# A change to a kernel

A Trainium2 kernel in Tile for eight cores. Each change is traced through the code before it is run; then its result is given, and at the end why.

## The inputs

From the reference program:

~~~python
D_MODEL = 1024
BATCH = 1
SEQ = 256
DEPTH = 2
CHUNK = 64
EPS = 1e-6
HG_HEADS = 4
HG_DK = 128
HG_DV = 128
HG_WIDTH = HG_HEADS * HG_DV
SW_HEADS = 8
KV_HEADS = 2
GROUP = SW_HEADS // KV_HEADS
HEAD_DIM = 64
SW_WIDTH = SW_HEADS * HEAD_DIM
KV_WIDTH = KV_HEADS * HEAD_DIM
WINDOW = 128
W_CHUNKS = WINDOW // CHUNK
IN_WIDTH = 4 * HG_WIDTH + SW_WIDTH + 2 * KV_WIDTH + 2 * D_MODEL
D_FF = 3584
N_EXPERTS = 8
TOP_K = 2
N_DENSE = (DEPTH + 1) // 2
N_MOE = DEPTH // 2
PLE_DIM = 256
kernel_name = "hybrid_hgrn2_swa_moe_trunk"
_drawn_inputs = setup_float32
def setup_float32(seed: int = 0) -> dict:
    key = jax.random.key(0)
    ks = jax.random.split(key, 24)
    f32 = jnp.float32
    def nrm(k, shape, fan_in):
        return jax.random.normal(k, shape, f32) * fan_in ** -0.5
    def gain(k, shape):
        return 1.0 + 0.02 * jax.random.normal(k, shape, f32)
    return {
        "x": jax.random.normal(ks[0], (BATCH, SEQ, D_MODEL), f32),
        "p": jax.random.normal(ks[1], (DEPTH, BATCH, SEQ, PLE_DIM), f32),
        "lb_logits": jax.random.normal(ks[2], (DEPTH, HG_WIDTH), f32),
        "g_mix": gain(ks[3], (DEPTH, D_MODEL)),
        "w_in": nrm(ks[4], (DEPTH, D_MODEL, IN_WIDTH), D_MODEL),
        "q_norm": gain(ks[5], (DEPTH, HEAD_DIM)),
        "k_norm": gain(ks[6], (DEPTH, HEAD_DIM)),
        "sinks": 0.5 * jax.random.normal(ks[7], (DEPTH, SW_HEADS), f32),
        "hgrn_norm": gain(ks[8], (DEPTH, HG_WIDTH)),
        "w_pa": nrm(ks[9], (DEPTH, HG_WIDTH, D_MODEL), HG_WIDTH),
        "w_pb": nrm(ks[10], (DEPTH, SW_WIDTH, D_MODEL), SW_WIDTH),
        "w_o": nrm(ks[11], (DEPTH, D_MODEL, D_MODEL), D_MODEL),
        "g_ffn": gain(ks[12], (DEPTH, D_MODEL)),
        "w_dense_gate": nrm(ks[13], (N_DENSE, D_MODEL, D_FF), D_MODEL),
        "w_dense_up": nrm(ks[14], (N_DENSE, D_MODEL, D_FF), D_MODEL),
        "w_dense_down": nrm(ks[15], (N_DENSE, D_FF, D_MODEL), D_FF),
        "w_router": nrm(ks[16], (N_MOE, D_MODEL, N_EXPERTS), D_MODEL),
        "w_moe_gate": nrm(ks[17], (N_MOE, N_EXPERTS, D_MODEL, D_FF), D_MODEL),
        "w_moe_up": nrm(ks[18], (N_MOE, N_EXPERTS, D_MODEL, D_FF), D_MODEL),
        "w_moe_down": nrm(ks[19], (N_MOE, N_EXPERTS, D_FF, D_MODEL), D_FF),
        "g_ple": gain(ks[20], (DEPTH, D_MODEL)),
        "w_ple_gate": nrm(ks[21], (DEPTH, D_MODEL, D_MODEL), D_MODEL),
        "w_ple_up": nrm(ks[22], (DEPTH, PLE_DIM, D_MODEL), PLE_DIM),
    }
def setup_float32(seed=0):
    import zlib
    import numpy as np
    out = dict(_drawn_inputs(seed))
    spreads = {}
    factors = {'q_norm': 6.389, 'k_norm': 3.697, 'sinks': 8.0, 'g_ple': 8.0}
    for name, (base, spread) in spreads.items():
        noise = np.random.default_rng([zlib.crc32(name.encode()), seed]).standard_normal(out[name].shape)
        drawn = base * np.exp(spread * noise) if base else spread * noise
        out[name] = __import__('jax').numpy.asarray(drawn.astype(out[name].dtype))
    for name, factor in factors.items():
        out[name] = (out[name] * factor).astype(out[name].dtype)
    return out
def setup_inputs():
    return {k: jnp.asarray(v).astype(jnp.bfloat16) for k, v in setup_float32(0).items()}
~~~

## The kernel

This version passes the check below. Parts that the changes do not touch are left out, as marked.

~~~python
import numpy as np
from concourse import mybir
import concourse.bass as bass
A = mybir.AluOpType
AF = mybir.ActivationFunctionType
AX = mybir.AxisListType
BF = mybir.dt.bfloat16
F16 = mybir.dt.float16
F32 = mybir.dt.float32
G8 = [list(range(8))]
ALL = ("core_a", "core_b", "hbm")
HEAD = ("core_a", "core_b")
EPS = 1e-6
CAP = 88
MORE = (256 - CAP + 1) // 2
RING = 27
DEPTH_Q = 6
NSEM = 18
def input_shard_spec():
    return {
        "lb_logits": (None, HEAD),
        "sinks": (None, ALL),
# ... lines 23 to 59 left out
def kernel(tc, ins, outs):
    nc = tc.nc
    V, S, P, T, Y = nc.vector, nc.scalar, nc.gpsimd, nc.tensor, nc.sync
# ... lines 63 to 67 left out
    with ExitStack() as es:
# ... lines 69 to 73 left out
        tmp = es.enter_context(tc.sbuf_pool(name="tmp", bufs=1))
        psp = es.enter_context(tc.psum_pool(name="psp", bufs=8))
        def ps(dt=F32):
            return psp.tile([128, 512 if dt == F32 else 1024], dt, tag="ps", name="ps")
# ... lines 78 to 80 left out
        SYNC = mybir.DependencyInfo(mybir.DependencyClass.Sync, mybir.DependencyReason.DATA)
        def ins_of(i):
            return getattr(i, "ins", i)
        def load(out, in_):
            inst = ins_of(Y.dma_start(out=out, in_=in_))
            if hold[0] is not None:
                tc.add_manual_dep(inst, hold[0].name, SYNC, reason="gate")
            elif len(paced) >= DEPTH_Q:
                tc.add_manual_dep(inst, paced[-DEPTH_Q].name, SYNC, reason="pace")
            paced.append(inst)
            return inst
        def later(t, fn):
            pending.append((t, fn))
        def stream(gate, us):
            hold[0] = ins_of(gate)
            while pending and us > 0:
                t, fn = pending.pop(0)
                fn()
                us -= t
        NOSYNC = mybir.DependencyInfo(mybir.DependencyClass.NoSync, mybir.DependencyReason.DATA)
        bank_last = {}
        def after(i, prev):
            tc.add_manual_dep(ins_of(i), ins_of(prev).name, NOSYNC, reason="order")
            return i
        def in_bank_order(out, i):
            prev = bank_last.get(out.tensor.name)
            if prev is not None:
                after(i, prev)
            bank_last[out.tensor.name] = i
            return i
        def mm(out, lhsT, rhs, start, stop):
            return in_bank_order(out, T.matmul(out, lhsT, rhs, start=start, stop=stop))
        def tr(out, in_, ident):
            return in_bank_order(out, T.transpose(out, in_, ident))
        def chunk():
            return ring.tile([128, 2048], BF, tag="ring", name="ring")
        xt = gat.tile([128, 2, 1024], BF, tag="part", name="xt")
# ... lines 118 to 120 left out
        misc = cst.tile([128, 512], F16, name="misc")
        S.dma_start(out=misc[:], in_=nc.inline_tensor(misc_np, name="misc_c")[:])
        grow = cst.tile([16, 128], BF, name="grow")
        S.dma_start(out=grow[:], in_=ins["g_mix"][:, :].rearrange("l (k f) -> (l k) f", f=128))
        grow2 = cst.tile([8, 128], BF, name="grow2")
        crev, tri, ones16, id16 = (misc[:, i * 128:(i + 1) * 128] for i in range(4))
        idf = cst.tile([128, 128], F32, name="idf")
        idb = cst.tile([128, 128], BF, name="idb")
        idbi = V.tensor_copy(idb[:], id16)
        onesb = cst.tile([128, 1], BF, name="onesb")
        V.memset(onesb[:], 1.0)
        mhalf = cst.tile([128, 4], F32, name="mhalf")
        V.memset(mhalf[:], -0.5)
        halves = cst.tile([128, 2], F32, name="halves")
        V.memset(halves[:, 0:1], 0.0)
        V.memset(halves[:, 1:2], 1.0)
        epsc = cst.tile([128, 1], F32, name="epsc")
        V.memset(epsc[:], EPS)
        wz = cst.tile([128, 512], F16, name="wz")
        V.memset(wz[:], 0.0)
        dummy = cst.tile([128, 1], F32, name="dummy")
        S.activation(dummy[:], epsc[:], AF.Softplus)
        flag = cst.tile([128, 1], F32, name="flag")
        V.tensor_copy(flag[:], halves[:, bass.ds(half, 1)])
        lbr = cst.tile([128, 2, 128], BF, name="lbr")
        W = [dict(), dict()]
# ... lines 147 to 149 left out
            def sec(nm, width):
                c = chunk()
                d["_" + nm] = c[:, 0:8 * width].rearrange("p (k f) -> p k f", k=8)
                d[nm] = c[:].rearrange("p (k s f) -> p k s f", k=8, s=2) if width == 256 else d["_" + nm]
            def put(nm, a, b, reg, off):
                load(d["_" + nm][:, :, a:b], w[:, :, bass.ds(reg + off, b - a)])
# ... lines 156 to 169 left out
        def load_small(l):
            d = W[l]
            pap = ins["w_pa"][l].rearrange("(k p) f -> p k f", p=128)
            pbp = ins["w_pb"][l].rearrange("(k p) f -> p k f", p=64)
            wop = ins["w_o"][l].rearrange("(k p) f -> p k f", p=128)
            def new(nm, n):
                d[nm] = wsm.tile([128, n, 128], BF, tag=nm, name=f"{nm}{l}")
            return [lambda: (new("pa", 4), load(d["pa"][:], pap)),
                    lambda: (new("pb", 8), load(d["pb"][0:64], pbp)),
                    lambda: (new("wo", 8), load(d["wo"][:], wop))]
        def load_ple(l):
            d = W[l]
            def new(nm, shape):
                d[nm] = wsm.tile([128] + shape, BF, tag=nm, name=f"{nm}{l}")
            return [lambda: (new("p", [2, 256]), load(d["p"][:], ins["p"][l, 0].rearrange("(t p) f -> p t f", p=128))),
                    lambda: (new("pu", [2, 128]), load(d["pu"][:], ins["w_ple_up"][l].rearrange("(k p) f -> p k f", p=128))),
                    lambda: (new("pg", [8, 128]), load(d["pg"][:], ins["w_ple_gate"][l].rearrange("(k p) f -> p k f", p=128)))]
        cmat = cst.tile([128, 1024], F16, name="cmat")
        mask = cst.tile([128, 1024], F16, name="mask")
        qkg_b = cst.tile([128, 2, 2, 64], BF, name="qkg_b")
        snk_b = cst.tile([128, 2, 1], BF, name="snk_b")
        wr_b = cst.tile([128, 8], BF, name="wr_b")
        def load_consts():
            load(cmat[:], nc.inline_tensor(c_np, name="cmat_c")[:])
        def load_consts2():
            load(mask[:], nc.inline_tensor(m_np, name="mask_c")[:])
        for i, nm in enumerate(("g_ffn", "g_ple", "hgrn_norm", "lb_logits")):
            P.dma_start(out=grow2[2 * i:2 * i + 2, :], in_=ins[nm][:, :])
        P.dma_start(out=snk_b[:], in_=ins["sinks"][:, :].partition_broadcast(128))
        P.dma_start(out=wr_b[:], in_=ins["w_router"][0])
        def load_tiny(prev, pool_prev):
            after(S.dma_start(out=qkg_b[:, :, 0, :], in_=ins["q_norm"][:, :].partition_broadcast(128)), prev)
            after(S.dma_start(out=qkg_b[:, :, 1, :], in_=ins["k_norm"][:, :].partition_broadcast(128)), prev)
            after(P.dma_start(out=lbr[:], in_=ins["lb_logits"][:, :].partition_broadcast(128)), pool_prev)
        for fn in load_win(0, load_consts, load_consts2):
            fn()
# ... lines 206 to 209 left out
        def load_ff(nm, tl, i):
            src = ins[nm][0].rearrange("(k p) f -> p k f", p=128)
            load(tl[i][:, 0:1792].rearrange("p (k f) -> p k f", k=4), src[:, 4 * i:4 * i + 4, :])
        def load_fd(i):
            load(fd[i][0:112, :].rearrange("p (k f) -> p k f", k=2),
                 ins["w_dense_down"][0].rearrange("(k p) f -> p k f", p=112)[:, 2 * i:2 * i + 2, :])
# ... lines 216 to 230 left out
        def moe_chunk(lst, src, kk):
            c = chunk()
            load(c[:].rearrange("p (k f) -> p k f", k=kk), src)
            lst.append(c)
# ... lines 235 to 242 left out
        xb = [cst.tile([128, 2048], F16, name=f"xb{i}") for i in range(3)]
        sgs = [cst.tile([128, 8, 2], F32, name=f"sgs{i}") for i in range(4)]
        sgm = cst.tile([128, 8, 18], F32, name="sgm")
# ... lines 246 to 248 left out
        def next_buf():
            turn[0] += 1
            return xb[(turn[0] - 1) % 3][:].rearrange("p (r f) -> p r f", r=8)
        def send(out, in_, pat="R p f -> S p R f", a2a=False):
            r = free_sems.pop(0)
            inc = cc.remote_dma_broadcast_einops(out, in_, remote_sem=r, **({"rearrange": pat} if a2a else {"repeat": pat}))
            cc.wait_inc(r, inc, acquire=[out])
        def keep_warm(dep, n, prev=None):
            wps = ps()
            for _ in range(n):
                i = mm(wps[:], dep, wz[:], start=True, stop=True)
                if prev is not None:
                    after(i, prev)
        keep_warm(wz[:, 0:128], 6)
        gcol = cst.tile([128, 24], F32, name="gcol")
        lnlb = cst.tile([128, 128], F32, name="lnlb")
        qkg = cst.tile([128, 2, 2, 64], F32, name="qkg")
        snk = cst.tile([128, 2], F32, name="snk")
        wr = cst.tile([128, 8], F32, name="wr")
        ssq = act.tile([128, 2], F32, name="ssq0")
        sqk = tmp.tile([128, 1024], F16, tag="Dq", name="sqk", bufs=1)
        for tt in range(2):
            sqi = S.activation(sqk[:], xt[:, tt, :], AF.Square, accum_out=ssq[:, tt:tt + 1])
        pow_last = [None]
        def rstd_of(ssq_ap, n, width, nm):
            r2 = act.tile([128, 4], F32, tag="rt" + nm, name="rt" + nm)
            pow_last[0] = P.tensor_tensor(r2[:, 0:width], ssq_ap, mhalf[:, 0:width], A.pow)
            return ssq_ap, r2
        def token_diag(rt):
            dg = tmp.tile([128, 2, 128], F16, tag="dg", name="dg")
            for tt in range(2):
                V.tensor_scalar(dg[:, tt, :], id16, rt[:, tt:tt + 1], 32.0, A.mult, A.mult)
            return dg
        def token_bcast(dg):
            bp = ps()
            mm(bp[:, 0:256], ones16, dg[:].rearrange("p t f -> p (t f)"), start=True, stop=True)
            return bp
        def to_rb(bp, prev=None):
            rb = tmp.tile([128, 256], F32, tag="rb", name="rb")
            i = V.tensor_copy(rb[:], bp[:, 0:256])
            if prev is not None:
                after(i, prev)
            return rb
        gcol2 = cst.tile([128, 8], F32, name="gcol2")
        gfh = cst.tile([128, 2], F32, name="gfh")
        gmix1 = cst.tile([128, 1], F32, name="gmix1")
        kab = cst.tile([128, 2, 2], F32, name="kab")
        ghalf = cst.tile([128, 2], F32, name="ghalf")
        def qk_consts(prev):
            for l in range(2):
                after(V.tensor_scalar(qkg[:, l, 0, :], qkg_b[:, l, 0, :], 0.125, None, A.mult), prev)
                after(V.tensor_copy(qkg[:, l, 1, :], qkg_b[:, l, 1, :]), prev)
            after(V.tensor_copy(snk[:], snk_b[:, :, 0]), prev)
            after(V.tensor_copy(idf[:], id16), prev)
        def gain_consts(prev, pe_prev):
            gps2 = ps(BF)
            after(tr(gps2[:, 0:8], grow2[:, :], idb[0:8, 0:8]), pe_prev)
            after(V.tensor_copy(gcol2[:], gps2[:, 0:8]), prev)
            V.tensor_scalar(ghalf[:], gcol2[:, 4:6], -0.5 * 128 ** 0.5, None, A.mult)
            V.tensor_scalar(gfh[:], gcol2[:, 0:2], 0.5, None, A.mult)
            after(V.tensor_copy(gmix1[:], gcol[:, bass.ds(pid + 8, 1)]), prev)
            after(V.tensor_copy(wr[:], wr_b[:]), prev)
        xsl = tmp.tile([128, 2, 128], BF, tag="xsl", name="xsl")
        hT = gat.tile([128, 8, 256], F16, tag="hT", name="hT")
# ... lines 313 to 315 left out
        for tt in range(2):
            for k in range(8):
                i = tr(xps[k // 2][:, k % 2 * 256 + tt * 128:k % 2 * 256 + tt * 128 + 128], xt[:, tt, k * 128:(k + 1) * 128], idb[:])
                if prev is not None:
                    after(i, prev)
                prev = i
            if tt == 0:
                prev = after(tr(gps[:, 0:16], grow[:, :], idb[0:16, 0:16]), prev)
        gci = V.tensor_copy(gcol[:, 0:16], gps[:, 0:16])
        for k in range(8):
            src = xps[k // 2][:, k % 2 * 256:k % 2 * 256 + 256]
            if k // 2 == 3:
                S.activation(hT[:, k, :], src, AF.Copy, scale=gcol[:, k:k + 1])
            else:
                V.tensor_scalar(hT[:, k, :], src, gcol[:, k:k + 1], None, A.mult)
        V.tensor_scalar(ssq[:], ssq[:], 1024 * EPS, None, A.add)
        V.memset(kab[:, 0, 0:1], -0.5)
        V.memset(kab[:, 0, 1:2], 0.5)
        ms, rt = rstd_of(ssq[:], 1024, 2, "x")
        load_tiny(sqi, pow_last[0])
        scl = (ms, rt, token_diag(rt))
        V.tensor_copy(xsl[:], xt[:, :, bass.ds(pid * 128, 128)])
        pt = ps(BF)
        for tt in range(2):
            lt = after(tr(pt[:, tt * 128:(tt + 1) * 128], xsl[:, tt, :], idb[:]), prev)
        keep_warm(wz[:, 0:128], 3, lt)
        xs = act.tile([128, 256], F32, tag="xr", name="xs0", bufs=3)
        V.tensor_copy(xs[:], pt[:, 0:256])
        def ple_up(l):
# ... lines 345 to 348 left out
            pT = tmp.tile([128, 512], BF, tag="pT", name="pT")
# ... lines 350 to 357 left out
                        mm(pp[:, tt * 128:(tt + 1) * 128], pT[:, kk * 256 + tt * 128:kk * 256 + tt * 128 + 128], W[l]["pu"][:, kk, :], start=kk == 0, stop=kk == 1)
            pu = act.tile([128, 256], F32, tag="pu", name=f"pu{l}")
            V.tensor_scalar(pu[:], pp[:, 0:256], 0.5, None, A.mult)
            return pu
        st_done = [None]
        def stats_payload(x_sl, width, nm, hxf=None, xs_=1.0):
            sq = tmp.tile([128, 256], BF, tag="sq", name="sq")
            sqi = S.activation(sq[:], x_sl, AF.Square, scale=xs_)
            if nm == "mix1":
                after(S.activation(lnlb[:], lnlb[:], AF.Softplus), sqi)
            sp = ps()
            for tt in range(2):
                mm(sp[:, tt * width:tt * width + 1], sq[:, tt * 128:(tt + 1) * 128], onesb[:, 0:1], start=True, stop=True)
                if width > 1:
                    mm(sp[:, tt * width + 1:tt * width + 9], hxf[:, tt * 128:(tt + 1) * 128], wr[:], start=True, stop=True)
            st = act.tile([128, 2 * width], F32, name="st" + nm)
            if width == 1:
                st_done[0] = V.tensor_scalar(st[:], sp[:, 0:2], 128 * EPS, None, A.add)
            else:
                stv, spv = (a.rearrange("p (t c) -> p t c", t=2) for a in (st[:], sp[:, 0:2 * width]))
                V.tensor_scalar(stv[:, :, 0:1], spv[:, :, 0:1], 128 * EPS, None, A.add)
                st_done[0] = V.tensor_copy(stv[:, :, 1:], spv[:, :, 1:])
            return st
        def norm_gather(x_sl, gc, nm, nload, nwarm=8, data_first=False, xs_=1.0, diag=True):
            pay = act.tile([128, 256], F16, tag="pay", name="pay" + nm, bufs=4)
            done = V.tensor_scalar(pay[:], x_sl, gc, None, A.mult)
            hg = next_buf()
            sg = sgs.pop(0)
            if data_first:
                send(hg, pay[:])
            st = stats_payload(x_sl, 1, nm, xs_=xs_)
            send(sg[:], st[:])
            if not data_first:
                send(hg, pay[:])
            stream(st_done[0], nload)
            keep_warm(pay[:, 0:128], nwarm)
            s2 = act.tile([128, 2], F32, name="s2" + nm)
            V.tensor_reduce(s2[:], sg[:].rearrange("p r c -> p c r"), AX.X, A.add)
            ms, rt = rstd_of(s2[:], 1024, 2, "x")
            return hg, (ms, rt, token_diag(rt) if diag else None)
        def mixer(l, hT, scl, nl, hl):
            w = W[l]
            ms, rt, dg = scl
            nrt = tmp.tile([128, 5], F32, tag="nrt", name="nrt")
            rown = nrt[:, 2:3]
            V.tensor_copy(rown, rt[:, bass.ds(half, 1)])
            V.tensor_scalar(nrt[:, 0:1], rown, -32.0, None, A.mult)
            V.tensor_scalar(nrt[:, 1:2], rt[:, 0:1], -32.0, None, A.mult)
            V.tensor_scalar(nrt[:, 3:5], rt[:, 0:2], 32.0, None, A.mult)
            hown = gat.tile([128, 8, 128], F16, tag="hown", name="hown")
            V.tensor_copy(hown[:, 0:4, :], hT[:, 0:4, bass.ds(half * 128, 128)])
            V.tensor_copy(hown[:, 4:8, :], hT[:, 4:8, bass.ds(half * 128, 128)])
            fiw = w["fi"].rearrange("p k s f -> p k (s f)")
            fps = ps()
            for k in range(8):
                mm(fps[:, 0:256], hown[:, k, :], fiw[:, k, :], start=k == 0, stop=k == 7)
            for k in range(8):
                mm(fps[:, 256:512], hT[:, k, 0:128], fiw[:, k, :], start=k == 0, stop=k == 7)
            fv = fps[:].rearrange("p (t s f) -> p t s f", t=2, s=2)
            bp = token_bcast(dg)
            qps = ps()
            for i, (src, s) in enumerate((("fi", 0), ("qg", 0), ("qg", 1))):
                for k in range(8):
                    qpl = mm(qps[:, i * 128:(i + 1) * 128], w[src][:, k, s, :], hown[:, k, :], start=k == 0, stop=k == 7)
            rbo = tmp.tile([128, 128], F32, tag="rbo", name="rbo")
            rboi = V.tensor_copy(rbo[:], bp[:, bass.ds(half * 128, 128)])
            lf = tmp.tile([128, 2, 128], F16, tag="lf", name="lf")
            iv = tmp.tile([128, 2, 128], F16, tag="iv", name="iv")
            if l == 0:
                for t in range(2):
                    sl = S.activation(lf[:, t, :], fv[:, t, 0, :], AF.Softplus, scale=nrt[:, t:t + 1])
            else:
                zb = tmp.tile([128, 2, 128], F32, tag="zb", name="zb")
                l1 = tmp.tile([128, 2, 128], F32, tag="l1", name="l1")
                for t in range(2):
                    V.scalar_tensor_tensor(zb[:, t, :], fv[:, t, 0, :], nrt[:, t:t + 1], lnlb[:], A.mult, A.subtract)
                    S.activation(l1[:, t, :], fv[:, t, 0, :], AF.Softplus, scale=nrt[:, t:t + 1])
                for t in range(2):
                    sl = S.activation(zb[:, t, :], zb[:, t, :], AF.Softplus)
                    V.tensor_tensor(lf[:, t, :], l1[:, t, :], zb[:, t, :], A.subtract)
            D = tmp.tile([128, 8, 128], F16, tag="D", name="D", bufs=1)
            eps_ = []
            for b in range(2):
                ep = ps()
                epl = after(mm(ep[:], lf[:, 0, :], cmat[:, b * 512:(b + 1) * 512], start=True, stop=True), qpl)
                eps_.append(ep)
            zq = tmp.tile([128, 3, 128], F32, tag="zq", name="zq")
            zqi = V.tensor_tensor(zq[:], qps[:, 0:384].rearrange("p (a f) -> p a f", a=3), rbo[:].unsqueeze(1).broadcast_to([128, 3, 128]), A.mult)
            if l == 0:
                qk_consts(zqi)
                gain_consts(zqi, epl)
            th = tmp.tile([128, 3, 128], F32, tag="sg", name="sg", bufs=1)
            tht = after(S.activation(th[:], zq[:], AF.Tanh, scale=0.5), sl)
            for b in range(2):
                tht = after(S.activation(D[:, b * 4:b * 4 + 4, :].rearrange("p a f -> p (a f)"), eps_[b][:], AF.Exp, scale=-1.0), tht)
            sps = ps()
            for tt in range(2):
                for k in range(8):
                    spl_ = after(mm(sps[:, tt * 192:tt * 192 + 192], hT[:, k, tt * 128:(tt + 1) * 128], w["sw"][:, k, :], start=k == 0, stop=k == 7), epl)
            qk = sps[:, 0:384].rearrange("p (t c) -> p t c", t=2)[:, :, 0:128]
            sq2 = tmp.tile([128, 2, 128], F32, tag="sq2", name="sq2")
            after(S.activation(sq2[:], qk, AF.Square), tht)
            gp = ps()
            gate_mm = lambda sl: [mm(gp[:, s * 256:(s + 1) * 256], w["gt"][:, k, s, :], hT[:, k, :], start=k == 0, stop=k == 7) for s in sl for k in range(8)]
            ss = tmp.tile([128, 2, 2], F32, tag="ss", name="ss")
            V.tensor_reduce(ss[:].rearrange("p s t -> p t s"), sq2[:].rearrange("p t (s d) -> p t s d", s=2), AX.X, A.add)
            ev = tmp.tile([128, 2, 2], F32, tag="ev", name="ev")
            V.tensor_scalar(ev[:], ms[:, 0:2].unsqueeze(1).broadcast_to([128, 2, 2]), EPS / 1024, None, A.mult)
            V.scalar_tensor_tensor(ev[:], ss[:], 1.0 / 64, ev[:], A.mult, A.add)
            rq = tmp.tile([128, 2, 2], F32, tag="rq", name="rq")
            for s in (1, 0):
                P.tensor_tensor(rq[:, s, :], ev[:, s, :], mhalf[:, 0:2], A.pow)
            for t in range(2):
                S.activation(iv[:, t, :], fv[:, t, 1, :], AF.Copy, scale=nrt[:, t:t + 1])
            qn = tmp.tile([128, 2, 2, 64], F32, tag="qn", name="qn")
            for tt in range(2):
                V.tensor_tensor(qn[:, 0, tt, :], qk[:, tt, 0:64], qkg[:, l, 0, :], A.mult)
            for tt in range(2):
                V.scalar_tensor_tensor(qn[:, 1, tt, :], qk[:, tt, 64:128], rq[:, 1, tt:tt + 1], qkg[:, l, 1, :], A.mult, A.mult)
            gate_mm([0])
            tp = ps()
            for s in range(2):
                for tt in range(2):
                    tr(tp[0:64, s * 256 + tt * 128:s * 256 + tt * 128 + 128], qn[:, s, tt, :], idf[:])
            kk = tmp.tile([128, 128], F16, tag="kk", name="kk")
            V.tensor_scalar(kk[:], th[:, 0, :], kab[:, l, 0:1], kab[:, l, 1:2], A.mult, A.add)
            q = tmp.tile([128, 128], F16, tag="q", name="q")
            V.scalar_tensor_tensor(q[:], th[:, 1, :], 1.0, zq[:, 1, :], A.add, A.mult)
            qkT = tmp.tile([64, 512], F32, tag="qkT", name="qkT", bufs=1)
            S.activation(qkT[:, 0:256], tp[0:64, 0:256], AF.Copy)
            S.activation(qkT[:, 256:512], tp[0:64, 256:512], AF.Copy)
            sc = ps()
            scv = sc[:, 0:256].rearrange("p (j c) -> p j c", j=2)
            V.memset(scv[0:64, 0, 64:128], -1e30)
            Dq = tmp.tile([128, 8, 128], F16, tag="Dq", name="Dq", bufs=1)
            Dk = tmp.tile([128, 7, 128], F16, tag="Dk", name="Dk", bufs=1)
            Sm = tmp.tile([128, 1024], F16, tag="Sm", name="Sm", bufs=1)
            op = ps()
            dq_last = [None]
            def levels(b):
                nk = 4 - b
                V.tensor_tensor(Dk[:, 4 * b:4 * b + nk, :], D[:, 4 * b:4 * b + nk, :], kk[:].unsqueeze(1).broadcast_to([128, nk, 128]), A.mult)
                dq_last[0] = V.tensor_tensor(Dq[:, 4 * b:4 * b + 4, :], D[:, 4 * b:4 * b + 4, :], q[:].unsqueeze(1).broadcast_to([128, 4, 128]), A.mult)
                sp = ps()
                for i in range(4):
                    lv = b * 4 + i
                    if lv < 7:
                        mm(sp[:, i * 128:(i + 1) * 128], Dk[:, lv, :], Dq[:, lv, :], start=True, stop=True)
                    else:
                        mm(sp[:, i * 128:(i + 1) * 128], kk[:], q[:], start=True, stop=True)
                return sp
            def masked(b, sp):
                V.tensor_tensor(Sm[:, b * 512:(b + 1) * 512], sp[:], mask[:, b * 512:(b + 1) * 512], A.mult)
                for i in range(4):
                    mm(op[:, 0:128], Sm[:, (4 * b + i) * 128:(4 * b + i + 1) * 128], iv[:, 0, :], start=b + i == 0, stop=False)
            sp0 = levels(0)
            for n in range(4):
                b = 64 * (n % 2)
                if n == 0:
                    mm(scv[0:64, 0, 0:64], qkT[:, 0:64], qkT[:, 256:320], start=True, stop=True)
                elif n == 2:
                    for i in range(2):
                        mm(scv[0:64, 1, i * 64:i * 64 + 64], qkT[:, 128:192], qkT[:, 384 - i * 64:448 - i * 64], start=True, stop=True)
                else:
                    ws = 64 * (n - 1)
                    mm(scv[64:128, n // 2, :], qkT[:, n * 64:n * 64 + 64], qkT[:, 256 + ws:256 + ws + 128], start=True, stop=True)
            sp1 = levels(1)
            masked(0, sp0)
            mx = tmp.tile([128, 10], F32, tag="mx", name="mx")
            V.tensor_reduce(mx[:, 0:2], scv, AX.X, A.max)
            V.tensor_tensor(mx[:, 8:10], mx[:, 0:2], rq[:, 0, :], A.mult)
            V.tensor_scalar(mx[:, 2:4], mx[:, 8:10], snk[:, l:l + 1], -1.0, A.max, A.mult)
            pr = tmp.tile([128, 2, 128], F16, tag="pr", name="pr")
            for j in range(2):
                S.activation(pr[:, j, :], scv[:, j, :], AF.Exp, bias=mx[:, 2 + j:3 + j], scale=rq[:, 0, j:j + 1], accum_out=mx[:, 4 + j:5 + j])
            S.activation(mx[:, 6:8], mx[:, 2:4], AF.Exp, bias=snk[:, l:l + 1])
            masked(1, sp1)
            rp = ps()
            mm(rp[:, 0:128], crev, lf[:, 1, :], start=True, stop=True)
            kd = tmp.tile([128, 128], F32, tag="kd", name="kd")
            S.activation(kd[:], rp[:, 0:128], AF.Exp, scale=-1.0)
            kp = tmp.tile([128, 128], F32, tag="kp", name="kp")
            S.activation(kp[:], lf[:, 1, :], AF.Exp, scale=-1.0)
            V.tensor_scalar(kp[:], kp[:], -0.5, 0.5, A.mult, A.add)
            kd2 = tmp.tile([128, 128], F16, tag="kd2", name="kd2")
            V.scalar_tensor_tensor(kd2[:], kd[:], flag[:, 0:1], kp[:], A.mult, A.mult)
            spl = mm(rp[:, 128:256], kd2[:], iv[:, 1, :], start=True, stop=True)
            st = tmp.tile([128, 128], F16, tag="st", name="st")
            V.tensor_copy(st[:], rp[:, 128:256])
            mm(op[:, 0:128], Dq[:, 7, :], st[:], start=False, stop=True)
            V.tensor_tensor(mx[:, 4:6], mx[:, 4:6], mx[:, 6:8], A.add)
            V.reciprocal(mx[:, 0:2], mx[:, 4:6])
            for j in range(2):
                V.tensor_scalar(pr[:, j, :], pr[:, j, :], mx[:, j:j + 1], None, A.mult)
            pps = ps(F16)
            for j in range(2):
                tr(pps[:, j * 128:(j + 1) * 128], pr[:, j, :], id16)
            v3 = tmp.tile([128, 3, 64], F16, tag="v3", name="v3")
            for t in range(2):
                S.activation(v3[:, 2 * t, :], sps[:, t * 192 + 128:t * 192 + 192], AF.Copy, scale=nrt[:, 3 + t:4 + t])
            V.tensor_copy(v3[0:64, 1, :], v3[0:64, 2, :])
            V.tensor_copy(v3[64:128, 1, :], v3[64:128, 0, :])
            pT = tmp.tile([128, 256], F16, tag="prT", name="prT")
            S.activation(pT[:], pps[:, 0:256], AF.Copy)
            pay = act.tile([128, 256], F16, tag="pay", name=f"ypay{l}", bufs=4)
            sq = tmp.tile([128, 128], F32, tag="osq", name="osq")
            so = tmp.tile([128, 2], F32, tag="so", name="so")
            S.activation(sq[:], op[:, 0:128], AF.Square, accum_out=so[:, 0:1])
            o16 = tmp.tile([128, 128], F16, tag="o16", name="o16")
            V.tensor_copy(o16[:], op[:, 0:128])
            ro = tmp.tile([128, 1], F32, tag="ro", name="ro")
            V.tensor_scalar(so[:, 1:2], so[:, 0:1], 128 * EPS, None, A.add)
            P.tensor_tensor(ro[:], so[:, 1:2], mhalf[:, 0:1], A.pow)
            gs = tmp.tile([128, 128], F32, tag="gs", name="gs")
            gsi = V.scalar_tensor_tensor(gs[:], th[:, 2, :], 1.0, zq[:, 2, :], A.add, A.mult)
# ... lines 573 to 578 left out
            dgo = tmp.tile([128, 128], F16, tag="dgo", name="dgo")
# ... lines 580 to 584 left out
            stream(done, nl[0])
            after(P.tensor_copy(w["pb"][64:128], w["pb"][0:64]), dgm)
            for i in gate_mm([1]):
                gl = after(i, dgm)
            keep_warm(wz[:, 0:128], 3, gl)
            rb = to_rb(bp, done)
            gt = tmp.tile([128, 2, 256], F32, tag="gt", name="gt", bufs=1)
# ... lines 592 to 603 left out
            m1 = tmp.tile([128, 256], F32, tag="m1", name="m1")
            V.scalar_tensor_tensor(m1[:], gt[:, 0, :], 1.0, pap[:, 0:256], A.add, A.mult)
            m2 = tmp.tile([128, 256], F32, tag="m2", name="m2")
# ... lines 607 to 609 left out
            mp = act.tile([128, 256], F16, tag="pay", name=f"mpay{l}", bufs=4)
# ... lines 611 to 620 left out
            return wp[:, 0:256]
        def split16(x_sl, f, nm):
            hl = tmp.tile([128, 2, 256], F16, tag="hl", name="hl" + nm)
            V.tensor_scalar(hl[:, 0, :], x_sl, f, None, A.mult)
            V.scalar_tensor_tensor(hl[:, 1, :], x_sl, f, hl[:, 0, :], A.mult, A.subtract)
            return hl
        def add_split(out, hl):
            for i in range(2):
                mm(out, id16, hl[:, i, :], start=i == 0, stop=False)
        def reduce_scatter(part, done, hl, nload, l=None, nwarm=4):
            rx = next_buf()
            send(rx, part[:], "R p S f -> S p R f", a2a=True)
            stream(done, nload)
            pu = None if l is None else ple_up(l)
            keep_warm(part[:, 0, 0:128], nwarm)
            rp = ps()
            add_split(rp[:, 0:256], hl)
            for r in range(8):
                mm(rp[:, 0:256], id16, rx[:, r, :], start=False, stop=r == 7)
            return rp[:, 0:256], pu
        def keep(x_ps, f, nm):
            x = act.tile([128, 256], F32, tag="xr", name="x" + nm, bufs=3)
            V.tensor_scalar(x[:], x_ps, f, None, A.mult)
            return x
        def ple(l, x_ps, pu, nload):
            hT, (_, _, dg) = norm_gather(x_ps, gcol2[:, 2 + l:3 + l], f"ple{l}", nload, nwarm=7)
            x_sl = keep(x_ps, 1.0, f"2_{l}")
            rb = to_rb(token_bcast(dg))
            pp = ps()
            for k in range(8):
                mm(pp[:, 0:256], W[l]["pg"][:, k, :], hT[:, k, :], start=k == 0, stop=k == 7)
            th = tmp.tile([128, 256], F32, tag="th", name="th")
            V.tensor_tensor(th[:], pp[:, 0:256], rb[:], A.mult)
            S.activation(th[:], th[:], AF.Tanh, scale=0.5)
            V.scalar_tensor_tensor(th[:], th[:], 1.0, pu[:], A.add, A.mult)
            xn = act.tile([128, 256], F32, tag="xr", name=f"xn{l}", bufs=3)
            V.tensor_tensor(xn[:], x_sl[:], th[:], A.add)
            return xn
        def ple_out(l, x_ps, pu):
            hT, (_, rt, _) = norm_gather(x_ps, gcol2[:, 2 + l:3 + l], f"ple{l}", 99, nwarm=7, diag=False)
            x_sl = keep(x_ps, 1.0, f"2_{l}")
            xp = ps()
            for tt in range(2):
                tr(xp[:, tt * 128:(tt + 1) * 128], x_sl[:, tt * 128:(tt + 1) * 128], idf[:])
            xT = tmp.tile([128, 2, 128], F32, tag="xT", name="xT")
            V.tensor_copy(xT[:].rearrange("p t f -> p (t f)"), xp[:, 0:256])
            rh = tmp.tile([128, 2], F32, tag="rh", name="rh")
            V.tensor_scalar(rh[:], rt[:, 0:2], 16.0, None, A.mult)
            opay = act.tile([128, 2, 128], BF, name="opay")
            th = tmp.tile([128, 2, 128], F32, tag="th", name="th")
            for tt in range(2):
                pp = ps()
                for k in range(8):
                    mm(pp[:, 0:128], hT[:, k, tt * 128:(tt + 1) * 128], W[l]["pg"][:, k, :], start=k == 0, stop=k == 7)
                S.activation(th[:, tt, :], pp[:, 0:128], AF.Tanh, scale=rh[:, tt:tt + 1])
                V.scalar_tensor_tensor(th[:, tt, :], th[:, tt, :], 1.0, pu[:, tt * 128:(tt + 1) * 128], A.add, A.mult)
                V.tensor_tensor(opay[:, tt, :], xT[:, tt, :], th[:, tt, :], A.add)
            return opay
        wp = mixer(0, hT, scl, (2.9, 3.2), split16(xs[:], 2.0, "a0"))
        hT, (_, _, dg) = norm_gather(wp, gfh[:, 0:1], "ffn0", 14, nwarm=5, data_first=True, xs_=0.5)
        x1 = keep(wp, 0.5, "1_0")
        hl = split16(x1[:], 1.0, "b0")
        av = tmp.tile([128, 4, 256], F16, tag="Sm", name="av", bufs=1)
        for m in range(4):
            pgu = ps()
            for s, tl in enumerate((fg, fu)):
                for k in range(8):
                    wv = tl[k // 4][:, 0:1792].rearrange("p (k f) -> p k f", k=4)
                    mm(pgu[0:112, s * 256:(s + 1) * 256], wv[:, k % 4, m * 112:m * 112 + 112], hT[:, k, :], start=k == 0, stop=k == 7)
            if m == 0:
                rb = to_rb(token_bcast(dg))
            th = tmp.tile([128, 256], F32, tag="fth", name="fth")
            gu = tmp.tile([128, 2, 256], F32, tag=("D", "Dq")[m % 2], name="gu", bufs=1)
            V.tensor_tensor(gu[0:112], pgu[0:112, :].rearrange("p (s f) -> p s f", s=2), rb[0:112, :].unsqueeze(1).broadcast_to([112, 2, 256]), A.mult)
            S.activation(th[0:112, :], gu[0:112, 0, :], AF.Tanh, scale=0.5)
            z = tmp.tile([128, 256], F32, tag="fz", name="fz")
            P.tensor_tensor(z[0:112, :], gu[0:112, 0, :], gu[0:112, 1, :], A.mult)
            V.tensor_scalar(th[0:112, :], th[0:112, :], 0.5, 0.5, A.mult, A.add)
            V.tensor_tensor(av[0:112, m, :], th[0:112, :], z[0:112, :], A.mult)
        part = gat.tile([128, 8, 256], F16, tag="part", name="part")
        for d in range(0, 8, 2):
            dp = ps()
            for dd in range(2):
                for m in range(4):
                    wv = fd[m // 2][0:112, :].rearrange("p (k f) -> p k f", k=2)
                    mm(dp[:, dd * 256:(dd + 1) * 256], wv[:, m % 2, (d + dd) * 128:(d + dd + 1) * 128], av[0:112, m, :], start=m == 0, stop=m == 3)
            if d % 4:
                done = V.tensor_copy(part[:, d:d + 2, :].rearrange("p a f -> p (a f)"), dp[:])
            else:
                S.activation(part[:, d:d + 2, :].rearrange("p a f -> p (a f)"), dp[:], AF.Copy)
        lbt = cst.tile([128, 1], F32, name="lbt")
        tc.add_manual_dep(ins_of(V.tensor_tensor(lbt[:], gcol2[:, 6:7], gcol2[:, 7:8], A.subtract)), ins_of(done).name,
                          mybir.DependencyInfo(mybir.DependencyClass.NoSync, mybir.DependencyReason.DATA), reason="order")
        S.activation(lbt[:], lbt[:], AF.Tanh, scale=0.5)
        after(V.tensor_tensor(lnlb[:], lbr[:, 0, :], lbr[:, 1, :], A.subtract), done)
        V.tensor_scalar(kab[:, 1, 0:1], lbt[:], -0.25, -0.25, A.mult, A.add)
        V.tensor_scalar(kab[:, 1, 1:2], lbt[:], 0.25, 0.25, A.mult, A.add)
        x2p, pu = reduce_scatter(part, done, hl, 3, 0)
        xn = ple(0, x2p, pu, 4.7)
        hT, scl = norm_gather(xn[:], gmix1[:, 0:1], "mix1", 14.5, nwarm=9)
        wp = mixer(1, hT, scl, (3, 3), split16(xn[:], 2.0, "a1"))
        hxf = tmp.tile([128, 256], F32, tag="hxf", name="hxf")
        V.tensor_scalar(hxf[:], wp, gfh[:, 1:2], None, A.mult)
        st = stats_payload(wp, 9, "moe", hxf, xs_=0.5)
        hx16 = tmp.tile([128, 256], F16, tag="hx16", name="hx16")
        V.tensor_copy(hx16[:], hxf[:])
        pt = ps(F16)
        for tt in range(2):
            tr(pt[:, tt * 128:(tt + 1) * 128], hx16[:, tt * 128:(tt + 1) * 128], id16)
        hpay = act.tile([128, 256], F16, tag="pay", name="hpay", bufs=4)
        done = V.tensor_copy(hpay[:], pt[:, 0:256])
        htm = next_buf()
        sg = sgm
        send(sg[:], st[:])
        send(htm, hpay[:])
        stream(done, 999)
        x1 = keep(wp, 0.5, "1_1")
        hl = split16(x1[:], 1.0, "b1")
        keep_warm(hpay[:, 0:128], 5)
        L = act.tile([128, 2, 9], F32, name="L")
        V.tensor_reduce(L[:].rearrange("p t c -> p (t c)"), sg[:].rearrange("p r c -> p c r"), AX.X, A.add)
        _, rt = rstd_of(L[:, :, 0], 1024, 2, "x")
        m8 = act.tile([128, 2, 8], F32, name="m8")
        for tt in range(2):
            V.max(m8[:, tt, :], L[:, tt, 1:9])
        own = act.tile([128, 2], F32, name="own")
        V.tensor_copy(own[:], L[:, :, bass.ds(pid + 1, 1)].rearrange("p t o -> p (t o)"))
        iota = act.tile([128, CAP], F32, name="iota")
        P.iota(iota[:], pattern=[[1, CAP]], base=1, channel_multiplier=0, allow_small_or_imprecise_dtypes=True)
        sel16 = act.tile([128, 2], F16, name="sel16")
        V.tensor_tensor(sel16[:], own[:], m8[:, :, 1], A.is_ge)
        cp = ps()
        mm(cp[:, 0:2], tri, sel16[:], start=True, stop=False)
        mm(cp[:, 1:2], ones16, sel16[:, 0:1], start=False, stop=True)
        pos = act.tile([128, 2], F32, name="pos")
        V.tensor_tensor(pos[:], sel16[:], cp[:, 0:2], A.mult)
        gate = act.tile([128, 2], F32, name="gate")
        cnt = act.tile([128, 1], mybir.dt.int32, name="cnt")
        def gates(prev):
            dd = act.tile([128, 2], F32, name="dd")
            after(V.tensor_tensor(dd[:], m8[:, :, 1], m8[:, :, 0], A.subtract), prev)
            V.tensor_tensor(dd[:], dd[:], rt[:, 0:2], A.mult)
            w2 = act.tile([128, 2], F32, name="w2")
            S.activation(w2[:], dd[:], AF.Tanh, scale=16.0)
            is1 = act.tile([128, 2], F32, name="is1")
            V.tensor_tensor(is1[:], own[:], m8[:, :, 0], A.is_ge)
            V.tensor_scalar(is1[:], is1[:], 2.0, -1.0, A.mult, A.add)
            V.tensor_tensor(gate[:], is1[:], w2[:], A.mult)
            V.tensor_scalar(gate[:], gate[:], -0.5, 0.5, A.mult, A.add)
            ncp = ps()
            mm(ncp[:, 0:1], ones16, sel16[:, 0:1], start=True, stop=False)
            mm(ncp[:, 0:1], ones16, sel16[:, 1:2], start=False, stop=True)
            V.tensor_copy(cnt[:], ncp[:, 0:1])
        part = gat.tile([128, 8, 256], F16, tag="part", name="part")
        def gather(n):
            Pd = act.tile([128, 2, CAP], F16, tag="Pd", name="Pd")
            for tt in range(2):
                pd = V.tensor_scalar(Pd[:, tt, 0:n], iota[:, 0:n], pos[:, tt:tt + 1], rt[:, tt:tt + 1], A.is_equal, A.mult)
            hs = act.tile([128, 8, CAP], F16, tag="hs", name="hs")
            for b in range(2):
                hp = ps()
                for tt in range(2):
                    for k in range(4):
                        mm(hp[:, k * n:(k + 1) * n], htm[:, b * 4 + k, tt * 128:(tt + 1) * 128], Pd[:, tt, 0:n], start=tt == 0 and k == 0, stop=tt == 1 and k == 3)
                hv, hpv = hs[:, b * 4:b * 4 + 4, 0:n], hp[:, 0:4 * n].rearrange("p (k c) -> p k c", k=4)
                if b:
                    S.activation(hv, hpv, AF.Copy, scale=32.0)
                else:
                    pd = V.tensor_scalar(hv, hpv, 32.0, None, A.mult)
            return hs, pd
        def scatter_weights(n):
            Pg = act.tile([128, 2, CAP], F16, tag="Pg", name="Pg")
            for tt in range(2):
                V.tensor_scalar(Pg[:, tt, 0:n], iota[:, 0:n], pos[:, tt:tt + 1], gate[:, tt:tt + 1], A.is_equal, A.mult)
            pgp = ps(F16)
            for tt in range(2):
                tr(pgp[0:n, tt * 128:(tt + 1) * 128], Pg[:, tt, 0:n], id16)
            PgT = act.tile([CAP, 256], F16, tag="PgT", name="PgT")
            V.tensor_copy(PgT[0:n, :], pgp[0:n, 0:256])
            return PgT
        def swiglu(n, gc, uc, hs, out):
            pg_ = ps()
            pu_ = ps()
            for pt_, c in ((pg_, gc), (pu_, uc)):
                wv = c[:].rearrange("p (k f) -> p k f", k=8)
                for i in range(2):
                    for k in range(8):
                        mm(pt_[:, i * n:(i + 1) * n], wv[:, k, i * 128:(i + 1) * 128], hs[:, k, 0:n], start=k == 0, stop=k == 7)
            th = tmp.tile([128, 2 * CAP], F32, tag="mth", name="mth")
            S.activation(th[:, 0:2 * n], pg_[:, 0:2 * n], AF.Tanh, scale=0.5)
            z = tmp.tile([128, 2 * CAP], F32, tag="mz", name="mz")
            V.scalar_tensor_tensor(z[:, 0:2 * n], th[:, 0:2 * n], 1.0, pg_[:, 0:2 * n], A.add, A.mult)
            two = lambda a: a[:, 0:2 * n].rearrange("p (a c) -> p a c", a=2)
            V.scalar_tensor_tensor(out, two(z), 0.5, two(pu_), A.mult, A.mult)
        def down(n, yp, c, m, first, last):
            wv = c[:].rearrange("p (k f) -> p k f", k=2)
            for i in range(2):
                for hh in range(2):
                    mm(yp[hh][0:n, :], m[:, i, 0:n], wv[:, i, hh * 512:(hh + 1) * 512], start=first and i == 0, stop=last and i == 1)
# ... lines 820 to 833 left out
        ma = act.tile([128, 28, CAP], F16, tag="ma", name="ma")
# ... lines 835 to 846 left out
        yT = tmp.tile([128, 8, CAP], F16, tag="D", name="yT", bufs=1)
        ys = tmp.tile([128, 1024], F16, tag="Dq", name="ys", bufs=1)
# ... lines 849 to 865 left out
        with tc.If(n_own > CAP):
            acc = gat.tile([128, 1024], F32, tag="hT", name="acc")
            V.tensor_scalar(pos[:], pos[:], -float(CAP), None, A.add)
            with tc.For_i(0, 2, 1):
# ... lines 870 to 872 left out
                with tc.For_i(0, 14, 1) as j:
# ... lines 874 to 876 left out
                    m2 = act.tile([128, 2, CAP], F16, tag="ma", name="m2")
# ... lines 878 to 883 left out
                ys = tmp.tile([128, 1024], F16, tag="Dq", name="ys", bufs=1)
# ... lines 885 to 895 left out
~~~

## The check

Each version is built for the chip and then run in the instruction-level simulator with its race detector on. The run must end, and the outputs must be finite and agree with the reference within bounds. A version can fail by a data race, a semaphore race, a deadlock, NaN or inf, wrong values, a read of memory that it has not written, or a refusal by the build. The simulator fills memory that was never written with NaN and refuses most reads of bytes that still belong to an earlier tile. Tile gives a tile its slot at its first write; tiles of one tag take their slots in the order in which the code first writes them, while other ready work may be reordered; a deadlock over slots is found when the kernel is built.

## Change 1, to the kernel above

~~~diff
--- before.py
+++ after.py
@@ -455,18 +455,19 @@
                 for k in range(8):
                     spl_ = after(mm(sps[:, tt * 192:tt * 192 + 192], hT[:, k, tt * 128:(tt + 1) * 128], w["sw"][:, k, :], start=k == 0, stop=k == 7), epl)
             qk = sps[:, 0:384].rearrange("p (t c) -> p t c", t=2)[:, :, 0:128]
-            sq2 = tmp.tile([128, 2, 128], F32, tag="sq2", name="sq2")
-            after(S.activation(sq2[:], qk, AF.Square), tht)
+            ss = tmp.tile([128, 2, 2], F32, tag="ss", name="ss")
+            sq2 = tmp.tile([128, 64], F32, tag="sq2", name="sq2")
+            for s in (1, 0):
+                for t in range(2):
+                    V.scalar_tensor_tensor(sq2[:], qk[:, t, s * 64:s * 64 + 64], 1.0, qk[:, t, s * 64:s * 64 + 64], A.mult, A.mult, accum_out=ss[:, s, t:t + 1])
             gp = ps()
             gate_mm = lambda sl: [mm(gp[:, s * 256:(s + 1) * 256], w["gt"][:, k, s, :], hT[:, k, :], start=k == 0, stop=k == 7) for s in sl for k in range(8)]
-            ss = tmp.tile([128, 2, 2], F32, tag="ss", name="ss")
-            V.tensor_reduce(ss[:].rearrange("p s t -> p t s"), sq2[:].rearrange("p t (s d) -> p t s d", s=2), AX.X, A.add)
             ev = tmp.tile([128, 2, 2], F32, tag="ev", name="ev")
             V.tensor_scalar(ev[:], ms[:, 0:2].unsqueeze(1).broadcast_to([128, 2, 2]), EPS / 1024, None, A.mult)
             V.scalar_tensor_tensor(ev[:], ss[:], 1.0 / 64, ev[:], A.mult, A.add)
             rq = tmp.tile([128, 2, 2], F32, tag="rq", name="rq")
             for s in (1, 0):
-                P.tensor_tensor(rq[:, s, :], ev[:, s, :], mhalf[:, 0:2], A.pow)
+                V.tensor_scalar(rq[:, s, :], ev[:, s, :], -0.5, None, A.pow)
             for t in range(2):
                 S.activation(iv[:, t, :], fv[:, t, 1, :], AF.Copy, scale=nrt[:, t:t + 1])
             qn = tmp.tile([128, 2, 2, 64], F32, tag="qn", name="qn")
@@ -717,7 +718,7 @@
         V.tensor_scalar(kab[:, 1, 1:2], lbt[:], 0.25, 0.25, A.mult, A.add)
         x2p, pu = reduce_scatter(part, done, hl, 3, 0)
         xn = ple(0, x2p, pu, 4.7)
-        hT, scl = norm_gather(xn[:], gmix1[:, 0:1], "mix1", 14.5, nwarm=9)
+        hT, scl = norm_gather(xn[:], gmix1[:, 0:1], "mix1", 14.5, nwarm=7)
         wp = mixer(1, hT, scl, (3, 3), split16(xn[:], 2.0, "a1"))
         hxf = tmp.tile([128, 256], F32, tag="hxf", name="hxf")
         V.tensor_scalar(hxf[:], wp, gfh[:, 1:2], None, A.mult)
~~~

### Trace

1. The diff, hunk by hunk.
 - Hunk 1a: `sq2` goes from [128, 2, 128] F32 filled by one ScalarE Square to [128, 64] F32 (tag "sq2"), written four times by `V.scalar_tensor_tensor`, whose `accum_out` writes `ss[:, s, t:t + 1]`.
 - Hunk 1b: the `after(..., tht)` on the Square and the `V.tensor_reduce` into `ss` are gone; `ss` (tag "ss") is created earlier.
 - Hunk 1c: `rq` is written by `V.tensor_scalar(..., -0.5, None, A.pow)` instead of `P.tensor_tensor(..., mhalf, A.pow)`.
 - Hunk 2: `nwarm` for "mix1" goes from 9 to 7.

2. Indices. `sps` is a [128, 512] F32 bank. `qk` is `sps[:, 0:384]` viewed as (t=2, c=192), cut to c 0:128. For s=1, t=0 the operand is columns 64:128, the k half; for t=1 it is 256:320. For s=0: 0:64 and 192:256. The old reduce split 128 as (s d), s=0 being columns 0:64, and wrote `ss` as "p s t -> p t s", so ss[s, t] held the sum for half s and token tile t. The new `ss[:, s, t:t + 1]` lands on the same element. All four trips together cover all four elements, so `ev`, which reads the whole of `ss`, meets no unwritten byte.

3. Does the accumulator output hold a sum of squares? The operation is (in0 * 1.0) * in1 with both inputs equal. No separate reduce operator is passed. The skill's Vector pages say an op with an accumulator output is the main instruction plus an accumulator read, and describe the accumulator as meant for fused op plus reduce, but do not state the default reduction of this builder. The printed code uses `accum_out` only on ScalarE. If the reduction followed the second op, a product would result; the natural meaning of an accumulate output is addition. This remains a modest doubt.

4. Are two PSUM inputs legal? Both `in0` and `in1` are `qk[:, t, ...]`, slices of `sps`, which `ps()` draws from the PSUM pool `psp`. The Trainium skill's PSUM page states that a VectorE instruction may take at most one tensor input from PSUM, and that a second is read as zeros with no error reported on trn2. The exemptions are pointer scalars and the MATCH pairs; this instruction is neither, since `in1` is a [128, 64] tensor.

5. Does the rest of the kernel ever do this? In `zq`, `qps` is PSUM and `rbo` is SBUF. In `lf`, both are SBUF. In `m1`, `gt` is SBUF and `pap` is PSUM. In `swiglu`, `th` is SBUF with `pg_`, then `z` is SBUF with `pu_`. In `qn`, `qk` meets `qkg` in SBUF. The printed passing lines keep one PSUM tensor per VectorE instruction; the old Square was a ScalarE op with a single input. The four new instructions are the only printed exceptions.

6. What follows on each reading? On the chip, squares become x * 0 = 0, so ss = 0 and ev = ms * EPS / 1024, making rq far too large: wrong values. In a check that builds for the chip, an operand rule of this kind may be enforced at build. If neither applies, squares are right and the numbers pass. The page says the chip reports no error; it does not say whether the builder or the simulator does.

7. Pow on VectorE. `V.tensor_scalar(rq[:, s, :], ev[:, s, :], -0.5, None, A.pow)` has one SBUF input, an immediate and an SBUF output, width 2. The same A.pow ran on GpSimd with `mhalf`, memset to -0.5, so the value is the same. Whether VectorE has pow is not stated by the Trainium skill; no contradiction is found.

8. Ordering. The four ops write the same `sq2` slot in turn on one queue, and Tile tracks those write-after-write edges. `sps` was written under `spl_` by TensorE; the VectorE reads carry a tracked dependency on it. Removing the ScalarE reader with its NoSync edge to `tht` leaves no wait without a source: `tht` is used only there after the Exp loop. `ss` has its first write before `ev` reads it. Tags "ss" and "sq2" are each written once per mixer call in the same order, so no slot cycle arises.

9. Hunk 2. `keep_warm(pay[:, 0:128], nwarm)` issues 7 matmuls into one fresh bank instead of 9; nobody reads that bank, and start=True stands on each. No result depends on it.

10. Weighing. Space shrinks, indices agree, order is tracked. The one breach is certain on every schedule: four VectorE instructions with two PSUM tensor inputs. Where the rule is checked when the kernel is built, that refusal comes first; where only the zero read is modelled, wrong values follow; where neither is, the version passes. The forecast is a refusal by the build.

Verdict before the run: the build refuses it (chance of passing: 27 in 100).

### Result

The version was refused by the build.

~~~text
AssertionError: scalar_tensor_tensor: in0 and in1 cannot both be in PSUM; an instruction reads at most one non-scalar input from PSUM (copy one to SBUF first)
~~~

## Trying a fix

Step 4 found this fault: the message's `in0` and `in1` are the two equal `qk` slices of `sps` in the new `scalar_tensor_tensor`. One operand must come from SBUF, so a VectorE copy of `qk` into `sq2` supplies it and keeps the squares on VectorE.

~~~diff
--- before.py
+++ after.py
@@ -457,8 +457,9 @@
             qk = sps[:, 0:384].rearrange("p (t c) -> p t c", t=2)[:, :, 0:128]
             ss = tmp.tile([128, 2, 2], F32, tag="ss", name="ss")
-            sq2 = tmp.tile([128, 64], F32, tag="sq2", name="sq2")
+            sq2 = tmp.tile([128, 2, 128], F32, tag="sq2", name="sq2")
+            V.tensor_copy(sq2[:], qk)
             for s in (1, 0):
                 for t in range(2):
-                    V.scalar_tensor_tensor(sq2[:], qk[:, t, s * 64:s * 64 + 64], 1.0, qk[:, t, s * 64:s * 64 + 64], A.mult, A.mult, accum_out=ss[:, s, t:t + 1])
+                    V.scalar_tensor_tensor(sq2[:, t, s * 64:s * 64 + 64], sq2[:, t, s * 64:s * 64 + 64], 1.0, qk[:, t, s * 64:s * 64 + 64], A.mult, A.mult, accum_out=ss[:, s, t:t + 1])
             gp = ps()
             gate_mm = lambda sl: [mm(gp[:, s * 256:(s + 1) * 256], w["gt"][:, k, s, :], hT[:, k, :], start=k == 0, stop=k == 7) for s in sl for k in range(8)]
~~~

Each instruction now has one PSUM tensor, `qk`, and one SBUF tensor, `sq2`. The four slices are disjoint and each is squared in place after the full copy. `sq2` returns to its old 1024 bytes per partition, so space is no more than before the change. What remains is whether `accum_out` adds here and whether VectorE accepts `A.pow`, both hidden by the first refusal. A pass is likely. Chance of passing: 84 in 100.

The patched version stopped with an error in the simulator.

~~~text
concourse.bass_interp.WorkerFailure: Worker process crashed during simulation: 1 (exit code 1), 2 (exit code 1), 3 (exit code 1), 4 (exit code 1), 5 (exit code 1), 6 (exit code 1), 7 (exit code 1), 8 (exit code 1)
Worker 1 raised NotImplementedError: DVE TensorScalarPtr wait:S[DVE_88]>=55 out=[dt.float32@rq_389_set+2:[[4, 128], [1, 2]]] in=[dt.float32@ev_386_set+2:[[4, 128], [1, 2]], -0.5] op0=AluOpType.pow reverse0=False op1=AluOpType.bypass reverse1=False apply_transpose=False is_tensor_scalar_addr=False is_scalar_tensor_tensor=False is_tensor_tensor_scan=False negate_second_output=False  update:S[DVE_88]++1 layer=timed_kernel: pow has no VectorE implementation on trn2 (neuron-cc rejects it); use GpSimd
(The other workers' errors are in this exception's `raised`, and on stderr.)
~~~

### A second try, on top of the first

The first fault is gone: the build accepted the squares, and the simulator now reaches a fault that the refusal hid. The first try's cause stood, but its patch left the pow in place. In all eight workers the run crashed; worker 1 names a VectorE instruction from `ev` to `rq` with -0.5 and `op0=AluOpType.pow`. The offset +2 with a count of 2 is `rq[:, 1, :]`, the first trip of `for s in (1, 0)`. The change's line `V.tensor_scalar(..., -0.5, None, A.pow)` set it off, since pow has no VectorE implementation on trn2. The power has to run on GpSimd, as in `rstd_of` and `ro`. `mhalf` still holds -0.5, and `ev` and `rq` are in SBUF, so that one line returns. No other printed VectorE line uses `A.pow`.

~~~diff
--- before.py
+++ after.py
@@ -469,5 +469,5 @@
             rq = tmp.tile([128, 2, 2], F32, tag="rq", name="rq")
             for s in (1, 0):
-                V.tensor_scalar(rq[:, s, :], ev[:, s, :], -0.5, None, A.pow)
+                P.tensor_tensor(rq[:, s, :], ev[:, s, :], mhalf[:, 0:2], A.pow)
             for t in range(2):
                 S.activation(iv[:, t, :], fv[:, t, 1, :], AF.Copy, scale=nrt[:, t:t + 1])
~~~

The GpSimd line is the one that passed before the change, with the same operands, and Tile orders it between the writes of `ev` and the reads of `rq`. No space is added. The simulator stopped at the first `rq` write, after the squares had run, so `accum_out` is accepted. Its sum is still unproven until the values are compared, and the lost edge on `tht` may reorder ScalarE work. A pass is likely. Chance of passing: 91 in 100.

The patched version passed the check.

The run confirms that, with the squares and their `accum_out` on VectorE and the pow on GpSimd, the outputs agree with the reference within bounds; the patched version was not run on a chip. The patch cures both faults. It gives up the pow on VectorE and adds a VectorE copy of `qk`. The drop of `nwarm` from 9 to 7 passed with the rest but was not tested alone. No other printed place needs mending.

## Why change 1 failed

The deciding rule, in the build's message and on the Trainium skill's PSUM page, allows a VectorE instruction at most one tensor input from PSUM. Before the change, `S.activation(sq2[:], qk, AF.Square)` took one input and `V.tensor_reduce` read SBUF. The second fault has its own rule, from the simulator: VectorE has no pow on trn2. `P.tensor_tensor` had kept that operation on GpSimd, with both operands in SBUF.

On a chip. The build refuses this version, so no program exists and nothing reaches a chip.

The trace in hindsight. The forecast of a refusal by the build was right, and step 4 decided it. Step 6 left open whether the build enforces the limit; the message settles that it does.

Step 10 is false in "The one breach", and in saying that the version passes where neither form of the PSUM rule is checked: the pow stops it too. Step 6 makes the same slip in "If neither applies, squares are right and the numbers pass". Step 7 doubted the pow but is false in "so the value is the same": VectorE has no pow on trn2, so it gives no value. The weighing in step 10 should have carried that doubt.

Step 8 is false in "each written once per mixer call": the loop runs 2 × 2 trips, so `sq2` and `ss` are each written four times per call. Only their tiles are made once per call.

Step 5 rested partly on a guess, as the line that makes `pap` is left out.

Step 3's doubt over `accum_out` is settled by the patched version, whose four instructions per mixer call use it and whose outputs agree with the reference.

To carry over. When a change gives a VectorE op two tensor inputs, trace each name back through its views to its pool; at most one may be a PSUM tile. A squaring that takes the same PSUM tensor as both `in0` and `in1` counts as two, and the build refused it here. When an operation such as pow moves to another engine in the same change, check that the new engine has it, since a first refusal can hide a second fault.
